# A change to a kernel

A Trainium2 kernel in raw Bass. Each change is traced through the code before it is run; then its result is given, and at the end why.

## The inputs

From the reference program:

~~~python
D_MODEL = 1024
BATCH = 1
SEQ = 256
DEPTH = 2
D_MIX = D_MODEL
HG_HEADS = 4
HG_DK = 64
HG_DV = 64
HG_QK = HG_HEADS * HG_DK
HG_W = HG_HEADS * HG_DV
GD_HEADS = 4
GD_DK = 128
GD_DV = 128
GD_QK = GD_HEADS * GD_DK
GD_W = GD_HEADS * GD_DV
RG_W = D_MIX - HG_W - GD_W
RG_BLOCKS = 4
RG_BD = RG_W // RG_BLOCKS
RG_C = 8.0
CONV_W = 4
D_FF = 2816
CHUNK = 64
EPS = 1e-6
SPLIT_SIZES = (HG_QK, HG_QK, HG_W, HG_W, GD_QK, GD_QK, GD_W, GD_W, GD_HEADS, GD_HEADS, RG_W, RG_W)
SPLIT_POINTS = tuple(int(p) for p in np.cumsum(SPLIT_SIZES)[:-1])
N_IN = int(sum(SPLIT_SIZES))
DEPTH_2 = 1
PLE_DIM = 256
RET_HEADS = 4
RET_QK_DIM = 256
RET_V_DIM = 512
RET_CHUNK = 128
RET_ROPE_BASE = 10000.0
DIL_GROUPS = ((128, 1), (512, 4), (2048, 16))
DIL_SLOTS = 8
DIL_HEAD_DIM = 64
DIL_BLOCK = 128
ROPE_THETA = 500000.0
ROPE_DIM = DIL_HEAD_DIM // 4
D_FF_2 = 4 * D_MODEL
RET_QK_W = RET_HEADS * RET_QK_DIM
RET_V_W = RET_HEADS * RET_V_DIM
DIL_HEADS = len(DIL_GROUPS) * DIL_SLOTS
def setup_inputs(seed=0):
    out = dict(first_inputs(seed))
    for name, value in second_inputs(seed + 1).items():
        if name != "x":
            out[name + "_2"] = value
    return out
def setup_inputs(seed=0):
    import zlib
    import numpy as np
    out = dict(_drawn_inputs(seed))
    spreads = {}
    factors = {'hg_norm_w': 4.696,
     'gd_norm_w': 3.373,
     'rg_br': 6.645,
     'rg_bi': 4.56,
     'norm_ffn2': 3.65,
     'b_gate_2': 8.0,
     'g_post_mix_2': 4.082,
     'g_pre_mlp_2': 12.963,
     'g_post_mlp_2': 19.656,
     'g_pre_ple_2': 33.549,
     'b_ple_gate_2': 64.0,
     'g_post_ple_2': 25.806}
    for name, (base, spread) in spreads.items():
        noise = np.random.default_rng([zlib.crc32(name.encode()), seed]).standard_normal(out[name].shape)
        drawn = base * np.exp(spread * noise) if base else spread * noise
        out[name] = jnp.asarray(drawn.astype(out[name].dtype))
    for name, factor in factors.items():
        out[name] = (out[name] * factor).astype(out[name].dtype)
    return out
~~~

## The kernel

This version passes the check below. Parts that the changes do not touch are left out, as marked.

~~~python
from contextlib import ExitStack
import numpy as np
import concourse.bass as bass
from concourse import mybir
ALU = mybir.AluOpType
ACT = mybir.ActivationFunctionType
AX = mybir.AxisListType
F32 = mybir.dt.float32
F32R = mybir.dt.float32r
I32 = mybir.dt.int32
P = 128
T = 256
NT = T // P
D = 1024
KD = D // P
# ... lines 16 to 18 left out
PANEL = KD * PC
EPS = 1e-6
LEVELS = [64, 32, 16, 8, 4, 2, 1]
HG_H, HG_D = 4, 64
GD_H, GD_D = 4, 128
HP = P // 2
GATES0 = 4 * 256 + 4 * 512
RGX0 = GATES0 + 2 * GD_H
RET_H, RET_QK, RET_V = 4, 256, 512
DIL_G, DIL_S, DIL_D = 3, 8, 64
DIL_HALF = DIL_D // 4 // 2
# ... lines 30 to 35 stand in the diff
        ("gd_norm_w", 2), ("gd_conv_w", 96), ("rg_conv_w", 16), ("rg_conv_b", 4), ("rg_br", 4),
        ("rg_bi", 4), ("rg_lambda", 4), ("dt_rows", 2), ("a_log_rows", 2)]
COL_AT = {}
NCOL = 0
for _name, _n in COLS:
    COL_AT[_name] = NCOL
    NCOL += _n
CONSTS = [("ident", P), ("head_ones", P), ("half_ident", HP),
# ... lines 44 to 89 left out
def build(nc, ap, out, stop_at=None):
    ctx = ExitStack()
    with ctx:
        def sb(name, shape, dt=F32):
            return ctx.enter_context(nc.sbuf_tensor(name, shape, dt))
        sems = {}
        def sem(name):
            if name not in sems:
                sems[name] = ctx.enter_context(nc.semaphore(name))
            return sems[name]
        raw = sb("raw", [P, RAW_SLOTS, PANEL])
        w_hi = sb("w_hi", [P, SPLIT_SLOTS, PANEL], F32R)
        w_lo = sb("w_lo", [P, SPLIT_SLOTS, PANEL], F32R)
# ... lines 103 to 105 left out
        op_lo = sb("op_lo", [P, OP_SLOTS, 2 * T], F32R)
        x = sb("x", [P, KD, T])
        u32 = sb("u32", [P, KD, T])
        sq = sb("sq", [P, KD, T])
        act_t = sb("act_t", [P, 2, 2 * T])
        hid = sb("hid", [P, 2, 2 * T])
        rstd = sb("rstd", [P, T])
# ... lines 113 to 121 left out
        acc = ctx.enter_context(nc.psum_tensor("acc", [P, KD * T], F32))
        colb = ctx.enter_context(nc.psum_tensor("colb", [P, 3, 2 * T], F32))
        aux = ctx.enter_context(nc.psum_tensor("aux", [P, 2 * T], F32))
        bank = [acc[:, 512 * i:512 * i + 512] for i in range(4)]
# ... lines 126 to 128 left out
        def c(name, i=0, n=1, rows=P):
            o = COL_AT[name] + i
            return cols[0:rows, o:o + n]
# ... lines 132 to 134 left out
        ident, ones, head_ones = k("ident", 0, P), one_row[:, :], k("head_ones", 0, P)
# ... lines 136 to 144 left out
        def bc(v, axis, n):
            s = list(v.shape)
            s.insert(axis, n)
            return v.unsqueeze(axis).broadcast_to(s)
# ... lines 149 to 219 left out
        schedule, panels, ops = [], [], []
        bank_users = []
        n_col = n_act = n_dve = n_row = 0
        count = {"norm": 0, "fill": 0, "x": 0, "normed": 0, "group": 0}
        early = [0, None]
        fresh = [False]
        n_scaled = [0]
        acc_reader = [None]
        def panel(src, kt, ncols, kind, xop, ready, **more):
            nonlocal n_col, n_act, n_dve, n_row
            r = dict(p=len(panels), src=src, kt=kt, nc=ncols, kind=kind, xop=xop, ready=ready, **more)
            if kind != "row" and early[0]:
                n_scaled[0] += 1
                r.update(xop=g_op(early[1]["ops"]), ready=[], gained=count["fill"] if early[0] == EARLY else None, scaled=n_scaled[0],
                         norm=count["norm"], fill=early[1], half=EARLY - early[0])
# ... lines 235 to 253 left out
        def wide(w, c0, ready, dst):
            nonlocal n_col, n_act
            for half in range(2):
                get = (lambda kk, half=half: u_op(4 * half + kk))
                r = dict(p=len(panels), src=w[:, 4 * half:4 * half + 4, c0:c0 + 2 * PC], kt=KD // 2, nc=2 * PC, kind="W",
                         xop=get, ready=ready, half=half, c=n_col, by="act", dst=dst)
# ... lines 260 to 279 left out
        def step(name, **more):
            schedule.append((name, dict(panel=len(panels), nx=count["x"], op=len(ops), **more)))
        def g_op(n_ops):
            def get(kk):
                return tuple(gained_chunk(t, n_ops, kk // 2)[:, kk % 2, :] for t in (op_hi, op_lo))
            return get
        def u_op(kk):
            return u_hi[:, kk, :], u_lo[:, kk, :]
        def fill(**more):
            count["fill"] += 1
            early[0] = EARLY
            early[1] = dict(n=count["fill"], panel=len(panels), ops=len(ops), **more)
# ... lines 292 to 298 stand in the diff
            n = norm_sum("x", "fill", gain=gain, at=at)
            f = fill(norm=n, gain=gain, at=at)
            return f
        def x_update(kind, **more):
            count["x"] += 1
            step("x_update", kind=kind, group=count["group"], **more)
            if kind in ("half", "whole"):
                acc_reader[0] = ("x_updated", 4 * count["x"])
            if kind == "post":
# ... lines 308 to 313 left out
        def op_tiles(r):
            def get(kk):
                s = r["r"] % OP_SLOTS
                return op_hi[:, s, T * kk:T * kk + T], op_lo[:, s, T * kk:T * kk + T]
# ... lines 318 to 320 left out
        def row_gemm_panel(w, i, r, first, last, base=None, woven=False):
            if r is not None:
                ready = [("op_ready", r["r"] + 1)]
                r["panel"] = len(panels)
                get = op_tiles(r)
            else:
                ready = base[0]
                get = (lambda kk, i=i: base[1](2 * i + kk))
            if first and acc_reader[0]:
                ready = ready + [acc_reader[0]]
# ... lines 331 to 357 left out
        def mixer(l):
            f = pre_norm("norm_mix", KD * l)
            w = kpn(ap["w_in"][l])
            ready = [("u_ready", 4 * f)]
# ... lines 362 to 445 left out
        def second_block():
# ... lines 447 to 564 left out
            for i in range(4):
                e = panel(kpn(ap["w_ple_gate_2"][0])[:, :, i * PC:(i + 1) * PC], KD, PC, "A", u_op,
                          [("u_ready", 4 * f)], by="act",
                          evac=("gate_bias", gate_t[:, 2 * i:2 * i + 2, :], "b_ple_gate_2", 2 * i, None))["n"]
            step("ple", evac=e)
            n = norm_sum("gated")
            x_update("post_gated", norm=n, gain="g_post_ple_2")
        if stop_at in (None, "first", "mix2", "mlp2"):
            second_block()
# ... lines 574 to 579 stand in the diff
        def col_bank_free(eng, n):
            by, done = bank_users[n]
            eng.wait_ge(sem(f"{by}_evac"), done)
        def bank_done(eng, r, b):
            if b < 3:
                eng.wait_ge(sem("acc_bank"), 3 * (r["group"] - 1) + b + 1)
            else:
                eng.wait_ge(sem("panel_used"), r["panel"])
# ... lines 588 to 595 left out
        def angles(eng, link, ang, turns, o, part, shift_turns, shift):
            magic = 12582912.0
            tt, ts = eng.tensor_tensor, eng.tensor_scalar
# ... lines 599 to 612 left out
        def _(sp):
# ... lines 614 to 617 left out
            for what, r in schedule:
                if what == "panel":
# ... lines 620 to 623 left out
                    if p >= RAW_SLOTS:
                        sp.wait_ge(sem("w_hi_ready"), p - RAW_SLOTS + 1)
                        sp.wait_ge(sem("w_lo_ready"), p - RAW_SLOTS + 1)
                    dst = raw[:, p % RAW_SLOTS, 0:r["kt"] * r["nc"]].rearrange("p (k n) -> p k n", k=r["kt"])
                    sp.dma_start(dst, r["src"]).then_inc(sem(f"raw_loaded{p % RAW_SLOTS}"), 16)
# ... lines 629 to 632 left out
        def _(pool):
            chain = [0]
            tt, ts = pool.tensor_tensor, pool.tensor_scalar
            def link(ins):
                chain[0] += 1
                ins.then_inc(sem("pool_chain"), 1)
                pool.wait_ge(sem("pool_chain"), chain[0])
            def gate_rows(r):
                pool.wait_ge(sem("gates_rcp"), r["l"] + 1)
                log1p(pool, link, gt[5], gt[4], gt[6], gt[7])
                ts(gt[5], gt[5], 1.0, None, ALU.mult).then_inc(sem("gates_log1p"), 1)
# ... lines 644 to 666 left out
            def rope(r):
                pool.wait_ge(sem("ret_sincos"), 1)
                pool.wait_ge(sem("act_evac"), r["evac"])
# ... lines 670 to 693 left out
            run = {"gate_rows": gate_rows, "rg_scan": rg_scan, "ret_tables": ret_tables, "rope": rope, "dil_tables": dil_tables,
# ... lines 695 to 699 left out
        def _(pe):
            def mm(o, a, b, start=True, stop=True):
                return pe.matmul(o, a, b, start=start, stop=stop, skip_group_check=True)
            def row_part(r, part):
                wh = split_view(w_hi, r).rearrange("p (k n) -> p k n", k=r["kt"])
                wl = split_view(w_lo, r).rearrange("p (k n) -> p k n", k=r["kt"])
                op_ready = dict(r["ready"]).get("op_ready")
                if part == 1:
                    pe.wait_ge(sem("w_lo_ready"), r["p"] + 1)
                if part == 2 and op_ready:
                    pe.wait_ge(sem("op_ready"), op_ready)
                for kk in range(r["kt"]):
                    xh, xl = r["xop"](kk)
                    for m in range(KD):
# ... lines 714 to 719 stand in the diff
                for name, v in r["ready"]:
# ... lines 721 to 727 stand in the diff
                wh = split_view(w_hi, r).rearrange("p (k n) -> p k n", k=r["kt"])
                wl = split_view(w_lo, r).rearrange("p (k n) -> p k n", k=r["kt"])
                if r["kind"] == "row" and r["last"]:
                    pe.wait_ge(sem("w_lo_ready"), p + 1)
                    if op_ready:
                        pe.wait_ge(sem("op_ready"), op_ready)
                    for b in range(4):
                        for kk in range(r["kt"]):
                            xh, xl = r["xop"](kk)
                            for m in (2 * b, 2 * b + 1):
                                o, m_ = acc[:, T * m:T * m + T], slice(P * m, P * m + P)
# ... lines 739 to 746 stand in the diff
                    for part in range(1 if r["woven"] else 3):
                        last = row_part(r, part)
                    if r["woven"]:
                        return
                elif r["kind"] == "P":
                    pe.wait_ge(sem("w_lo_ready"), p + 1)
                    pe.wait_ge(sem("op_ready"), op_ready)
                    for i, o in enumerate([colb[:, (r["c"] + i) % 3, :] for i in range(3)] + [aux[:, :]]):
                        if i < 3:
                            col_bank_free(pe, r["c"] + i - 3)
                        else:
                            pe.wait_ge(sem("rstd_ready"), r["norm"])
                        for m in range(2):
                            for kk in range(2):
                                xh, xl = r["xop"](kk)
# ... lines 762 to 764 left out
                        if i < 3:
                            last.then_inc(sem("p_bank"), 1)
                elif r["kind"] == "W":
                    for ms in ((0, 1),) if r["half"] == 0 else ((0,), (1,)):
                        for part in range(3):
                            if part == 2:
                                pe.wait_ge(sem("w_lo_ready"), p + 1)
                            for m in ms:
                                if r["half"] == 0 and part == 0:
                                    col_bank_free(pe, r["c"] + m - 3)
                                o, m_ = colb[:, (r["c"] + m) % 3, :], slice(P * m, P * m + P)
                                for kk in range(r["kt"]):
                                    xh, xl = r["xop"](kk)
                                    last = mm(o, (xh, xl, xh)[part][:, m_], (wh, wh, wl)[part][:, kk, :],
                                              r["half"] == 0 and part == 0 and kk == 0,
                                              r["half"] == 1 and part == 2 and kk == r["kt"] - 1)
# ... lines 781 to 807 stand in the diff
                last.then_inc(sem("norm_parts"), 1)
            def parts_sum(r):
                pe.wait_ge(sem("parts_copied"), r["fill"]["n"] - 1)
                mm(aux[:, T:2 * T], ones, rstd[:, :]).then_inc(sem("norm_summed"), 1)
            def norm_sum(r):
                if r["next"] == "fill" and r["n"] > 1:
# ... lines 814 to 819 stand in the diff
                    last = mm(aux[:, 0:T], ones, sq[:, kk, :], kk == 0, kk == KD - 1)
                last.then_inc(sem("norm_summed"), 1)
            def gd_ss(r):
                l = r["l"]
                pe.wait_ge(sem("gd_sq"), 4 * l + 4)
                for i in range(8):
                    last = mm(acc[:, T * i:T * i + T], ones, sq[:, i, :])
# ... lines 827 to 857 left out
            def gd_x0(r):
                l = r["l"]
                for j in range(NT):
                    pe.wait_ge(sem("gd_x"), 2 * l + j + 1)
                    for h in range(GD_H):
                        for b in halves:
                            at = slice(HP * h, HP * h + HP)
                            last = mm(bank[j][b, at], xx[b, j, 1, at], ident[b, b])
                    last.then_inc(sem("gd_x0"), 1)
            def gd_y(r):
                l, i = r["l"], r["i"]
                for j in range(NT):
# ... lines 870 to 872 left out
                    for h in range(GD_H):
                        at = slice(HP * h, HP * h + HP)
# ... lines 875 to 880 left out
            def gd_z(r):
                l, i = r["l"], r["i"]
                for j in range(NT):
# ... lines 884 to 888 left out
                    for h in range(GD_H):
                        at, at2 = slice(HP * h, HP * h + HP), slice(HP * (4 + h), HP * (5 + h))
# ... lines 891 to 899 left out
            def hg_level(r):
                l, n = r["l"], r["n"]
                if n == 0:
                    pe.wait_ge(sem("act_evac"), r["evac"])
# ... lines 904 to 913 left out
                for i in range(4 if n else 0):
                    ch, at, o = i // 2, P * (i % 2), slice(HP * i, HP * i + HP)
# ... lines 916 to 950 left out
                        last.then_inc(sem("panel_used"), 1)
# ... lines 952 to 992 left out
                    pe.wait_ge(sem("act_evac"), r["evac"])
# ... lines 994 to 1027 left out
            def dil(r):
                pe.wait_ge(sem("dil_turn_copied"), 12)
                pe.wait_ge(sem("act_evac"), r["evac"])
# ... lines 1031 to 1050 left out
                def values(a):
# ... lines 1052 to 1054 left out
                    for j in range(NT):
                        at = 2 * DIL_D * (a % 4) + DIL_D * j
# ... lines 1057 to 1083 left out
            run = {"panel": gemm, "norm_sum": norm_sum, "gd_ss": gd_ss, "rg_gates": rg_gates,
# ... lines 1085 to 1092 left out
        def _(act):
            chain = [0]
            def link(ins):
                chain[0] += 1
                ins.then_inc(sem("act_chain"), 1)
                act.wait_ge(sem("act_chain"), chain[0])
            def split_hi(r):
                p = r["p"]
                act.wait_ge(sem(f"raw_loaded{p % RAW_SLOTS}"), 16 * (p // RAW_SLOTS + 1))
                if p >= SPLIT_SLOTS:
                    act.wait_ge(sem("panel_used"), p - SPLIT_SLOTS + 1)
                act.activation(split_view(w_hi, r), raw[:, p % RAW_SLOTS, 0:r["kt"] * r["nc"]], ACT.Copy)\
                    .then_inc(sem("w_hi_ready"), 1)
            n_hi = [0]
            def split_hi_to(p):
                while n_hi[0] <= min(p, n_panels - 1):
                    split_hi(panels[n_hi[0]])
                    n_hi[0] += 1
# ... lines 1111 to 1115 left out
            def wide_out(r):
# ... lines 1117 to 1121 left out
                for m in range(NT):
                    if m == 0:
                        act.wait_ge(sem("wide_first"), n_wide[0])
                    else:
                        act.wait_ge(sem("panel_used"), r["p"] + 1)
                    act.activation(r["dst"][:, m, :], colb[:, (r["c"] + m) % 3, :], ACT.Copy).then_inc(sem("act_evac"), 1)
            def panel(r):
                split_hi_to(r["p"] + 1)
                if r.get("scaled"):
                    split_hi_to(r["p"] + 2)
                    if r["half"] == 0:
                        fill(r["fill"])
                if r["kind"] == "W":
# ... lines 1135 to 1147 stand in the diff
                if r.get("scaled"):
                    act.wait_ge(sem("scaled"), r["scaled"])
                else:
                    act.wait_ge(sem("panel_used"), r["p"] + 1)
                src = colb[:, r["c"] % 3, :]
                src2 = src.rearrange("p (a b) -> p a b", b=T)
                what = r["evac"]
                if what[0] == "silu_h":
                    act_t_free(what[1])
# ... lines 1157 to 1160 left out
                elif what[0] == "tap":
                    act.activation(what[1], src2, ACT.Copy)
                    for t in range(2):
                        ins = act.activation(what[2][:, t, :], src2[:, t, :], ACT.Copy, scale=c("gd_conv_w", what[3] + t))
                elif what[0] == "gate_bias":
                    if what[4] is not None and what[4] >= 2:
                        act.wait_ge(sem("ya_gated"), what[4] - 1)
                    for m in range(2):
                        dst = what[1] if len(what[1].shape) == 3 else what[1].rearrange("p (a b) -> p a b", b=T)
                        ins = act.activation(dst[:, m, :], src2[:, m, :], ACT.Sigmoid, bias=c(what[2], what[3] + m))
                else:
# ... lines 1172 to 1177 stand in the diff
                link(act.activation(o, s, ACT.Ln, bias=bias_eps, scale=scale))
                return act.activation(o, o, ACT.Exp, scale=-0.5, bias=b2)
            def norm_sum(r):
                def chunk(b):
                    if r["x"] == 0:
                        act.wait_ge(sem(f"x_loaded{b}"), 16)
                        act.wait_ge(sem("cols_loaded"), 16)
                    else:
                        act.wait_ge(sem("x_updated"), 4 * (r["x"] - 1) + b + 1)
                def high(b):
                    chunk(b)
                    if b == 3:
                        act.wait_ge(sem("panel_used"), r["panel"])
# ... lines 1191 to 1193 left out
                    ins.then_inc(sem("g_hi_ready"), 1)
                def square(b):
                    s = slice(2 * b, 2 * b + 2)
                    if r["src"] == "x":
                        chunk(b)
                        src = x[:, s, :]
                    elif r["src"] == "acc":
                        bank_done(act, r, b)
                        src = bank[b].rearrange("p (a t) -> p a t", t=T)
                    else:
# ... lines 1204 to 1209 stand in the diff
                        if r["next"] == "fill":
                            high(b)
                    if r["next"] == "fill":
                        split_hi_to(r["panel"])
                    ln_exp_tables()
                    act.wait_ge(sem("norm_summed"), r["n"])
# ... lines 1216 to 1221 stand in the diff
                split_hi_to(r["panel"] + 1)
                for b in (1, 2, 3):
                    square(b)
                ln_exp_tables()
                split_hi_to(r["panel"] + 2)
                act.wait_ge(sem("norm_parts"), r["fill"])
                act.activation(rstd[:, :], aux[:, 0:T], ACT.Copy).then_inc(sem("parts_copied"), 1)
                act.wait_ge(sem("norm_summed"), r["n"])
                rstd_from(rstd[:, :], aux[:, T:2 * T], 1.0 / (32 * D)).then_inc(sem("rstd_ready"), 1)
            def fill(r):
                for i in range(4):
                    act.wait_ge(sem("u32_ready"), 4 * (r["n"] - 1) + i + 1)
                    act.activation(u_hi[:, 2 * i:2 * i + 2, :], u32[:, 2 * i:2 * i + 2, :], ACT.Copy)\
                        .then_inc(sem("u_hi_ready"), 1)
            def op_hi_(r):
# ... lines 1237 to 1239 left out
                if r["r"] >= OP_SLOTS:
                    act.wait_ge(sem("panel_used"), ops[r["r"] - OP_SLOTS]["panel"] + 1)
                src = r["src"]
                if isinstance(src, tuple):
                    src = u32[:, 2 * src[1]:2 * src[1] + 2, :].rearrange("p a b -> p (a b)")
                act.activation(op_hi[:, r["r"] % OP_SLOTS, :], src, ACT.Copy).then_inc(sem("op_hi_ready"), 1)
# ... lines 1246 to 1250 left out
            def gate_rows(r):
# ... lines 1252 to 1256 left out
            def gd_conv(r):
# ... lines 1258 to 1261 left out
                if i < 4:
                    act.wait_ge(sem("gd_silu"), 6 * l + i + 1)
                    act.activation(sq[:, s, :], qkv[:, s, :], ACT.Square).then_inc(sem("gd_sq"), 1)
            def gd_ss(r):
# ... lines 1266 to 1269 left out
                act.activation(flat, acc[:, :], ACT.Ln, bias=bias_eps).then_inc(sem("gd_ss_read"), 1)
# ... lines 1271 to 1309 left out
            def gd_reset(l, j):
                yl4 = yl[:, j, :].rearrange("p (h t) -> p h t", t=HP)
                act.activation(yl4, bc(k("half_ident", 0, HP), 1, 4), ACT.Copy).then_inc(sem("gd_reset"), 1)
# ... lines 1313 to 1342 left out
            def hg_out(r):
# ... lines 1344 to 1351 left out
                for n in range(3):
                    act.wait_ge(sem("gd_turned"), 3 * l + n + 1)
                    dst = vtok[:, n, :] if n < 2 else ktok.rearrange("p a b -> p (a b)")
                    act.activation(dst, aux[:, :], ACT.Copy).then_inc(sem("gd_tok"), 1)
            def gd_chunks(r):
                l = r["l"]
                act.wait_ge(sem("hg_sum"), l + 1)
                rstd_from(hrs, tail(l)[1], 1.0 / HG_D).then_inc(sem("hg_rstd"), 1)
                act.wait_ge(sem("gd_state"), l + 1)
                act.activation(st.rearrange("p a b -> p (a b)"), tail(l)[0], ACT.Copy).then_inc(sem("gd_state_copied"), 1)
            def gd_norm(r):
                l = r["l"]
                for i in range(2):
                    s = slice(2 * i, 2 * i + 2)
                    act.wait_ge(sem("gd_o"), 2 * l + i + 1)
                    src = tail(l)[(2, 0)[i]].rearrange("p (a t) -> p a t", t=T)
                    act.activation(sq[:, 4 + 2 * i:6 + 2 * i, :], src, ACT.Square).then_inc(sem("gd_osq"), 1)
# ... lines 1369 to 1377 left out
            def ret_values(r):
# ... lines 1379 to 1382 left out
                if h >= 2:
                    act.wait_ge(sem("op_ready"), r["op"] - 2)
                link(act.activation(ry[h % 2].rearrange("p a b -> p (a b)"), colb[:, 0:2, :].rearrange("p a b -> p (a b)"), ACT.Copy))
                act.activation(sq[:, 0:4, :], ry[h % 2], ACT.Square).then_inc(sem("ret_sq"), 1)
            def ret_norm(r):
# ... lines 1388 to 1391 left out
                rstd_from(rstd[:, :], colb[:, 2, 0:T], 1.0 / RET_V).then_inc(sem("ret_r_ready"), 1)
# ... lines 1393 to 1395 left out
            def dil_turn(r):
                i = r["i"]
                act.wait_ge(sem("dil_turned"), i + 1)
                dst = (qt if i < 6 else kt_)[:, 2 * (i % 6):2 * (i % 6) + 2, :]
                act.activation(dst, aux[:, :].rearrange("p (a b) -> p a b", b=T), ACT.Copy).then_inc(sem("dil_turn_copied"), 1)
            def dil(r):
                def weights(a):
                    act.wait_ge(sem("dil_max"), a + 1)
                    d = ds_[a % 4]
                    for j in range(NT):
                        at, n = (0, 3 * P) if j == 0 else (3 * P, 6 * P)
# ... lines 1407 to 1421 left out
            run = {"panel": panel, "norm_sum": norm_sum, "op_hi": op_hi_, "setup": setup, "gate_rows": gate_rows,
# ... lines 1423 to 1432 left out
        def _(dve):
            chain = [0]
            def link(ins):
                chain[0] += 1
                ins.then_inc(sem("dve_chain"), 1)
                dve.wait_ge(sem("dve_chain"), chain[0])
            normed = [0]
            tt, ts, stt = dve.tensor_tensor, dve.tensor_scalar, dve.scalar_tensor_tensor
            def split_lo(r):
                p = r["p"]
                dve.wait_ge(sem("w_hi_ready"), p + 1)
# ... lines 1444 to 1451 stand in the diff
                split_lo_to(r["p"] + (0 if r.get("next_later") else 1))
                if r.get("scaled") and r["half"] == 0:
                    split_lo_to(r["p"] + 2)
                    fill(r["fill"])
                if r["kind"] in ("row", "W", "P"):
                    return
                src = colb[:, r["c"] % 3, :]
                if r.get("scaled"):
                    dve.wait_ge(sem("rstd_ready"), r["norm"])
                if r.get("scaled") or r["by"] == "dve":
                    dve.wait_ge(sem("panel_used"), r["p"] + 1)
                if r.get("scaled"):
                    s = src[:, 0:T * max(r["nc"] // P, 1)].rearrange("p (a t) -> p a t", t=T)
                    tt(s, s, bc(rstd[:, :], 1, r["nc"] // P), ALU.mult).then_inc(sem("scaled"), 1)
# ... lines 1466 to 1470 left out
                what = r["evac"]
                if what[0] == "h":
                    n = what[1]
                    dve.wait_ge(sem("act_evac"), what[2])
                    if n >= 2:
                        dve.wait_ge(sem("op_hi_ready"), n - 1)
                        dve.wait_ge(sem("op_ready"), n - 1)
                    tt(hid[:, n % 2, :], act_t[:, n % 2, :], src, ALU.mult).then_inc(sem("dve_evac"), 1)
                else:
                    dve.tensor_copy(what[1], src[0:what[3], 0:T]).then_inc(sem("dve_evac"), 1)
                    dve.wait_ge(sem("dve_evac"), r["n"])
            def relu2(r):
                dve.wait_ge(sem("act_evac"), r["evac"])
                n = r["r"]
                dve.wait_ge(sem("op_hi_ready"), n - 1)
                dve.wait_ge(sem("op_ready"), n - 1)
                tt(hid[:, n % 2, :], act_t[:, n % 2, :], act_t[:, n % 2, :], ALU.mult).then_inc(sem("hid_ready"), 1)
            def op_lo_(r):
                r = r["r"]
                dve.wait_ge(sem("op_hi_ready"), r["r"] + 1)
                src = r["src"]
                if isinstance(src, tuple):
                    src = u32[:, 2 * src[1]:2 * src[1] + 2, :].rearrange("p a b -> p (a b)")
                s = r["r"] % OP_SLOTS
                tt(op_lo[:, s, :], src, op_hi[:, s, :].bitcast(F32), ALU.subtract).then_inc(sem("op_ready"), 1)
            def g_lo_(r, b):
                dve.wait_ge(sem("g_hi_ready"), 4 * (r["n"] - 1) + b + 1)
                hi, lo = gained_chunk(op_hi, r["op"], b), gained_chunk(op_lo, r["op"], b)
                for t in range(2):
                    ins = stt(lo[:, t, :], x[:, 2 * b + t, :], c(r["gain"], r["at"] + 2 * b + t), hi[:, t, :].bitcast(F32),
                              ALU.mult, ALU.subtract)
                ins.then_inc(sem("gained"), 1)
            def gained(r):
                for b in range(4):
                    if r["nx"] == 0:
                        dve.wait_ge(sem(f"x_loaded{b}"), 16)
                        g_lo_(r, b)
# ... lines 1508 to 1515 stand in the diff
            def fill(r):
                dve.wait_ge(sem("rstd_ready"), r["norm"])
                dve.wait_ge(sem("panel_used"), r["panel"])
                for i in range(4):
                    for kk in (2 * i, 2 * i + 1):
                        ins = stt(u32[:, kk, :], x[:, kk, :], c(r["gain"], r["at"] + kk), rstd[:, :], ALU.mult, ALU.mult)
                    ins.then_inc(sem("u32_ready"), 1)
                for i in range(4):
                    dve.wait_ge(sem("u_hi_ready"), 4 * (r["n"] - 1) + i + 1)
# ... lines 1525 to 1530 stand in the diff
                    if r["kind"] in ("half", "whole"):
                        bank_done(dve, r, b)
                        ins = stt(x[:, s, :], bank[b].rearrange("p (a t) -> p a t", t=T),
                                  0.5 if r["kind"] == "half" else 1.0, x[:, s, :], ALU.mult, ALU.add)
                    elif r["kind"] == "final":
                        for i in (2 * b, 2 * b + 1):
# ... lines 1537 to 1551 stand in the diff
                        ins = stt(u32[:, i, :], gate_t[:, i, :], c(r["gain"], i), rstd[:, :], ALU.mult, ALU.mult)
                    link(ins)
                update[0] = chunk
                if not r["gained"]:
                    for b in range(4):
                        chunk(b)
            def setup(r):
                lam = c("rg_lambda", 0, 4)
                link(ts(small[:, 36:40], lam, -1.0, None, ALU.mult))
# ... lines 1561 to 1583 left out
            def gate_rows(r):
# ... lines 1585 to 1588 left out
                ts(g[2], g[0], c("dt_rows", l, 1, 8), None, ALU.add).then_inc(sem("gates_z"), 1)
# ... lines 1590 to 1593 left out
            def gate_cum(r):
# ... lines 1595 to 1605 left out
                stt(gates_c[:, :], g[1], k("sel_beta", 0, 1, 8), g[7], ALU.mult, ALU.add).then_inc(sem("gates_ready"), 1)
# ... lines 1607 to 1630 left out
            def rg_conv(r):
                l = r["l"]
                dve.wait_ge(sem("act_evac"), r["evac"])
                conv("rg_xc", xc, rg_in, lambda tap, t: c("rg_conv_w", 8 * l + 2 * tap + t), range(4), lambda t: c("rg_conv_b", 2 * l + t))
            def gd_conv(r):
                l, i = r["l"], r["i"]
                dve.wait_ge(sem("act_evac"), r["evac"])
# ... lines 1638 to 1652 left out
                dve.wait_ge(sem("act_evac"), r["evac"])
# ... lines 1654 to 1691 left out
                dve.wait_ge(sem("act_evac"), r["evac"])
# ... lines 1693 to 1699 left out
                dve.wait_ge(sem("act_evac"), r["evac"])
# ... lines 1701 to 1784 left out
                    dve.wait_ge(sem("act_evac"), r["evac"])
# ... lines 1786 to 1803 left out
            def ya_(r):
                dve.wait_ge(sem("panel_used"), r["panel"])
                dve.tensor_copy(ya.rearrange("p a b -> p (a b)"), acc[:, :]).then_inc(sem("ya_ready"), 1)
                dve.wait_ge(sem("ya_ready"), 1)
            def dil_rope(r):
                i = r["i"]
                dve.wait_ge(sem("dil_sincos"), 1)
                dve.wait_ge(sem("act_evac"), r["evac"])
# ... lines 1812 to 1825 left out
            def dil(r):
# ... lines 1827 to 1837 left out
                for p in range(DIL_S // 2):
                    for u in range(3):
                        i = 3 * p + u
                        dve.wait_ge(sem("dil_scores"), i + 1)
                        for par in range(2):
                            if p >= 2 and u == 0:
                                dve.wait_ge(sem("dil_p_turned"), 2 * (p - 2) + par + 1)
                            n, at = sum(v[3] for v in dil_units[u]), dil_units[u][0][4]
# ... lines 1846 to 1849 left out
                    for a in (2 * p, 2 * p + 1):
# ... lines 1851 to 1853 left out
                        ts(dneg[:, 2 * a:2 * a + 2], dmax[:, 2 * a:2 * a + 2], -1.0, None, ALU.mult).then_inc(sem("dil_max"), 1)
# ... lines 1855 to 1857 left out
            def dil_end(r):
                dve.wait_ge(sem("dil_o_turned"), 1)
                for i in range(2):
                    dve.tensor_copy(u32[:, 2 * i:2 * i + 2, :].rearrange("p a b -> p (a b)"), bank[i]).then_inc(sem("dil_ot"), 1)
                dve.wait_ge(sem("dil_ot"), 2)
            def gate_ya(r):
                i = r["i"]
                dve.wait_ge(sem("act_evac"), r["evac"])
                s = ya[:, 2 * i:2 * i + 2, :].rearrange("p a b -> p (a b)")
                tt(s, s, act_t[:, i % 2, :], ALU.mult).then_inc(sem("ya_gated"), 1)
            def yb_(r):
                dve.wait_ge(sem("panel_used"), r["panel"])
# ... lines 1870 to 1872 left out
            def mixed(r):
                i = r["i"]
                s = slice(2 * i, 2 * i + 2)
                dve.wait_ge(sem("act_evac"), r["evac"])
# ... lines 1877 to 1879 left out
                if i < 2:
                    dve.wait_ge(sem("op_hi_ready"), r["dil_op"])
                    dve.wait_ge(sem("op_ready"), r["dil_op"])
                tt(u32[:, s, :], yb[:, s, :], ya[:, s, :], ALU.add).then_inc(sem("mixed_ready"), 1)
            def ple(r):
                dve.wait_ge(sem("act_evac"), r["evac"])
                for b in range(4):
# ... lines 1887 to 1893 stand in the diff
                   "ret_scores": ret_scores, "ret_norm": ret_norm, "ya": ya_,
                   "dil_rope": dil_rope, "dil": dil, "gate_ya": gate_ya, "mixed": mixed, "yb": yb_, "dil_end": dil_end,
                   "ple": ple, "relu2": relu2, "setup": setup, "setup_rest": setup_rest, "gate_rcp": gate_rcp,
                   "gate_cum": gate_cum}
            dve.memset(bias_eps, EPS)
            dve.memset(bias_lndk, float(np.log(GD_D ** -0.5)))
            dve.memset(one_row[:, :], 1.0).then_inc(sem("ones_set"), 1)
            dve.wait_ge(sem("cols_loaded"), 16)
            for what, r in schedule:
# ... lines 1903 to 1945 left out
~~~

## The check

Each version is built for the chip and then run in the instruction-level simulator with its race detector on. The run must end, and the outputs must be finite and agree with the reference within bounds. A version can fail by a data race, a semaphore race, a deadlock, NaN or inf, wrong values, a read of memory that it has not written, or a refusal by the build. The simulator fills memory that was never written with NaN and refuses most reads of bytes that still belong to an earlier tile. The race detector takes semaphore waits and drains, with what follows from them, as order. Queue order serves between TensorE's matmuls and transposes, except in the row-tile case below; on another engine it does not order a compute instruction's write after an earlier compute instruction's read, whatever the distance. It also counts as data races, when nothing orders them, two engines on one PSUM bank and 32-partition quadrant, reads included; two matmuls from different row tiles of one tiling mode into one bank and quadrant; and two Pool instructions in which different Q7 cores both read or both write the same 16 partitions, the cores being counted from each operand's start partition. A wait on an engine's compute instruction covers its earlier compute instructions. Most reads of SBUF or PSUM bytes last written under another tensor's name are refused, padding included.

## Change 1, to the kernel above

~~~diff
--- before.py
+++ after.py
@@ -30,6 +30,7 @@
 RAW_SLOTS, SPLIT_SLOTS, OP_SLOTS = 3, 2, 4
 AHEAD = ("gd_ss", "spread")
 EARLY = 2
+SUM_LAG = {"acc": 1, "x": 2}
 COLS = [("norm_ffn1", 16), ("norm_mix", 16), ("norm_ffn2", 16), ("norm_final", 8), ("g_pre_mix_2", 8),
         ("g_post_mix_2", 8), ("g_pre_mlp_2", 8), ("g_post_mlp_2", 8), ("g_pre_ple_2", 8),
         ("g_post_ple_2", 8), ("b_gate_2", 16), ("b_ple_gate_2", 8), ("hg_lb", 4), ("hg_norm_w", 2),
@@ -292,7 +293,7 @@
             return count["fill"]
         def norm_sum(src, next_="x_update", **more):
             count["norm"] += 1
-            step("norm_sum", n=count["norm"], src=src, x=count["x"], group=count["group"], next=next_, fill=count["fill"], **more)
+            step("norm_sum", n=count["norm"], src=src, x=count["x"], group=count["group"], next=next_, fill=count["fill"], inside=0, **more)
             return count["norm"]
         def pre_norm(gain, at):
             step("gained", gain=gain, at=at, n=count["fill"] + 1)
@@ -574,6 +575,24 @@
         for i, (what, r) in enumerate(schedule):
             if what == "x_update":
                 r["gained"] = next((w for w, _ in schedule[i + 1:] if w in ("gained", "norm_sum")), None) == "gained"
+        n_inside, last_row, last_x = 0, None, None
+        for what, r in schedule:
+            if what == "x_update":
+                last_x = r
+            if what == "panel":
+                if r["kind"] == "row" and r["last"]:
+                    last_row = r
+                    r["sums"] = None
+                if r.get("gained") and last_x and last_x["kind"] not in ("half", "whole"):
+                    before = panels[r["p"] - 1]
+                    r["by_chunk"] = True
+                    if before["kind"] != "P":
+                        r["pair"] = panels[r["p"] + 1]
+                        r["pair"]["paired"] = True
+            if what == "norm_sum" and r["next"] == "x_update" and r["src"] in SUM_LAG:
+                n_inside += 1
+                r["inside"] = n_inside
+                last_row["sums"] = r
         n_x, n_panels = count["x"], len(panels)
         def split_view(t, r):
             return t[:, r["p"] % SPLIT_SLOTS, 0:r["kt"] * r["nc"]]
@@ -714,6 +733,31 @@
                         last = mm(acc[:, T * m:T * m + T], (wh, wl, wh)[part][:, kk, P * m:P * m + P], (xh, xh, xl)[part],
                                   r["first"] and part == 0 and kk == 0 and m % 2 == 0, False)
                 return last
+            def col_part(r, part, b, stop=False):
+                w = split_view((w_hi, w_hi, w_lo)[part], r).rearrange("p (k n) -> p k n", k=r["kt"])
+                u_ready = dict(r["ready"]).get("u_ready")
+                if part == 2 and b == 0:
+                    pe.wait_ge(sem("w_lo_ready"), r["p"] + 1)
+                if part == 1 and b == 1 and r.get("half") == 1 and r["norm"] > 1:
+                    parts_sum(r)
+                if r.get("gained") and part < 2:
+                    pe.wait_ge(sem(("g_hi_ready", "gained")[part]), 4 * (r["gained"] - 1) + b + 1)
+                if u_ready and part < 2:
+                    pe.wait_ge(sem(("u_hi_ready", "u_ready")[part]), u_ready - 3 + b)
+                for kk in (2 * b, 2 * b + 1):
+                    xh, xl = r["xop"](kk)
+                    xo = (xh, xl, xh)[part]
+                    for m in range(max(r["nc"] // P, 1)):
+                        o, m_ = colb[:, r["c"] % 3, T * m:T * m + T], slice(P * m, P * m + P)
+                        pair = (w[:, kk, m_], xo) if r["kind"] == "A" else (xo[:, m_], w[:, kk, :])
+                        last = mm(o, *pair, part == 0 and kk == 0 and m == 0, stop and kk == 2 * b + 1)
+                return last
+            def strips(r, b):
+                pe.wait_ge(sem("sq_ready"), 4 * (r["n"] - 1) + b + 1)
+                for kk in (2 * b, 2 * b + 1):
+                    g = slice(32 * (kk % 4), 32 * (kk % 4) + 32)
+                    last = mm(aux[g, 0:T], ones[:, 0:32], sq[:, kk, :], kk < 4, kk >= 2)
+                return last
             def gemm(r):
                 p = r["p"]
                 late = ("u_ready", "op_ready")
@@ -721,7 +765,7 @@
                     if name not in late:
                         pe.wait_ge(sem(name), v)
                 ready = dict(r["ready"])
-                u_ready, op_ready = ready.get("u_ready"), ready.get("op_ready")
+                op_ready = ready.get("op_ready")
                 if r["kind"] not in ("row", "W", "P") and r["c"] >= 3:
                     col_bank_free(pe, r["c"] - 3)
                 pe.wait_ge(sem("w_hi_ready"), p + 1)
@@ -739,8 +783,10 @@
                                 mm(o, wh[:, kk, m_], xh, r["first"] and kk == 0 and m % 2 == 0, False)
                                 mm(o, wh[:, kk, m_], xl, False, False)
                                 last = mm(o, wl[:, kk, m_], xh, False, kk == r["kt"] - 1)
-                        if b < 3:
-                            last.then_inc(sem("acc_bank"), 1)
+                        last.then_inc(sem("acc_bank" if b < 3 else "panel_used"), 1)
+                        if r["sums"] and SUM_LAG[r["sums"]["src"]] <= b < 3:
+                            strips(r["sums"], b - SUM_LAG[r["sums"]["src"]])
+                    return
                 elif r["kind"] == "row":
                     if op_ready:
                         pe.wait_ge(sem("op_hi_ready"), op_ready)
@@ -781,27 +827,30 @@
                         if ms == (0,):
                             last.then_inc(sem("wide_first"), 1)
                 else:
-                    for part in (0, 2, 1) if r.get("gained") or r.get("fresh") else (0, 1, 2):
-                        if part == 2:
-                            pe.wait_ge(sem("w_lo_ready"), p + 1)
-                        for kk in range(r["kt"]):
-                            xh, xl = r["xop"](kk)
-                            if part == 1 and kk == 2 and r.get("half") == 1 and r["norm"] > 1:
-                                parts_sum(r)
-                            if kk % 2 == 0 and r.get("gained") and part < 2:
-                                pe.wait_ge(sem(("g_hi_ready", "gained")[part]), 4 * (r["gained"] - 1) + kk // 2 + 1)
-                            if kk % 2 == 0 and u_ready and part < 2:
-                                pe.wait_ge(sem(("u_hi_ready", "u_ready")[part]), u_ready - 3 + kk // 2)
-                            w, xo = (wh, wh, wl)[part][:, kk, :], (xh, xl, xh)[part]
-                            for m in range(max(r["nc"] // P, 1)):
-                                o, m_ = colb[:, r["c"] % 3, T * m:T * m + T], slice(P * m, P * m + P)
-                                pair = (w[:, m_], xo) if r["kind"] == "A" else (xo[:, m_], w)
-                                last = mm(o, *pair, part == 0 and kk == 0 and m == 0, part > 0 and kk == r["kt"] - 1)
+                    if r.get("by_chunk"):
+                        for b in range(4):
+                            col_part(r, 0, b)
+                            col_part(r, 2, b)
+                            if r.get("pair"):
+                                if b == 0:
+                                    col_bank_free(pe, r["pair"]["c"] - 3)
+                                    pe.wait_ge(sem("w_hi_ready"), p + 2)
+                                col_part(r["pair"], 0, b)
+                        order = (1,)
+                    elif r.get("paired"):
+                        order = (1, 2)
+                    else:
+                        order = (0, 2, 1) if r.get("gained") or r.get("fresh") else (0, 1, 2)
+                    for part in order:
+                        for b in range(r["kt"] // 2):
+                            last = col_part(r, part, b, part == order[-1] and b == r["kt"] // 2 - 1)
                 last.then_inc(sem("panel_used"), 1)
                 if r.get("gained") and r["norm"] > 1:
                     parts(r)
             def parts(r):
                 pe.wait_ge(sem("sq_ready"), 4 * r["norm"])
+                if panels[r["p"] - 1]["kind"] == "P":
+                    pe.wait_ge(sem("act_evac"), panels[r["p"] - 1]["n"])
                 for kk in range(KD):
                     g = slice(32 * (kk % 4), 32 * (kk % 4) + 32)
                     last = mm(aux[g, 0:T], ones[:, 0:32], sq[:, kk, :], kk < 4, kk >= 4)
@@ -814,6 +863,17 @@
                     return
                 if r["n"] == 1:
                     pe.wait_ge(sem("ones_set"), 1)
+                if r["inside"]:
+                    for b in range(3 - SUM_LAG[r["src"]], 3):
+                        last = strips(r, b)
+                    last.then_inc(sem("sum_parts"), 1)
+                    pe.wait_ge(sem("sum_copied"), r["inside"])
+                    mm(aux[:, T:2 * T], ones, rstd[:, :], True, False)
+                    pe.wait_ge(sem("sq_ready"), 4 * r["n"])
+                    for kk in (6, 7):
+                        last = mm(aux[:, T:2 * T], ones, sq[:, kk, :], False, kk == 7)
+                    last.then_inc(sem("norm_summed"), 1)
+                    return
                 for kk in range(KD):
                     if kk % 2 == 0:
                         pe.wait_ge(sem("sq_ready"), 4 * (r["n"] - 1) + kk // 2 + 1)
@@ -1135,13 +1195,10 @@
                     wide_out(r)
                     return
                 if r["kind"] == "P":
-                    for i in range(4):
-                        if i < 3:
-                            act.wait_ge(sem("p_bank"), i + 1)
-                        else:
-                            act.wait_ge(sem("panel_used"), r["p"] + 1)
+                    for i in range(3):
+                        act.wait_ge(sem("p_bank"), i + 1)
                         act.activation(r["dst"][:, 2 * i:2 * i + 2, :].rearrange("p a b -> p (a b)"),
-                                       colb[:, (r["c"] + i) % 3, :] if i < 3 else aux[:, :], ACT.Copy).then_inc(sem("act_evac"), 1)
+                                       colb[:, (r["c"] + i) % 3, :], ACT.Copy).then_inc(sem("act_evac"), 1)
                     return
                 if r["kind"] == "row" or r["by"] != "act":
                     return
@@ -1172,6 +1229,9 @@
                     fn = {"copy": ACT.Copy, "gelu": ACT.Gelu_apprx_tanh, "sigmoid": ACT.Sigmoid, "silu": ACT.Silu}[what[0]]
                     ins = act.activation(what[1], src2, fn)
                 ins.then_inc(sem("act_evac"), 1)
+            def resident_end(r):
+                act.wait_ge(sem("panel_used"), r["p"] + 1)
+                act.activation(r["dst"][:, 6:8, :].rearrange("p a b -> p (a b)"), aux[:, :], ACT.Copy).then_inc(sem("act_evac"), 1)
             def ln_exp_tables():
                 act.preload_act_table_set("natural_log_exp_and_others")
             def rstd_from(o, s, scale, b2=0.0):
@@ -1204,6 +1264,15 @@
                         act.wait_ge(sem("gated_ready"), b + 1)
                         src = gate_t[:, s, :]
                     act.activation(sq[:, s, :], src, ACT.Square).then_inc(sem("sq_ready"), 1)
+                if r["inside"]:
+                    ln_exp_tables()
+                    for b in range(4):
+                        square(b)
+                    act.wait_ge(sem("norm_summed"), r["n"])
+                    rstd_from(rstd[:, :], aux[:, T:2 * T], 1.0 / D).then_inc(sem("rstd_ready"), 1)
+                    if panels[r["panel"]].get("pair"):
+                        split_hi_to(r["panel"] + 1)
+                    return
                 if r["next"] != "fill" or r["n"] == 1:
                     for b in range(4):
                         square(b)
@@ -1216,6 +1285,8 @@
                     rstd_from(rstd[:, :], aux[:, 0:T], 1.0 / D).then_inc(sem("rstd_ready"), 1)
                     return
                 high(0)
+                if panels[r["panel"] - 1]["kind"] == "P":
+                    resident_end(panels[r["panel"] - 1])
                 square(0)
                 for b in (1, 2, 3):
                     high(b)
@@ -1444,8 +1515,8 @@
                 tt(split_view(w_lo, r), raw[:, p % RAW_SLOTS, 0:r["kt"] * r["nc"]],
                    split_view(w_hi, r).bitcast(F32), ALU.subtract).then_inc(sem("w_lo_ready"), 1)
             n_lo = [0]
-            def split_lo_to(p):
-                while n_lo[0] <= min(p, n_panels - 1) and not panels[n_lo[0]].get("gained"):
+            def split_lo_to(p, gained_too=False):
+                while n_lo[0] <= min(p, n_panels - 1) and (gained_too or not panels[n_lo[0]].get("gained")):
                     split_lo(panels[n_lo[0]])
                     n_lo[0] += 1
             def panel(r):
@@ -1508,8 +1579,7 @@
                     else:
                         update[0](b)
                     if b == (0 if r["nx"] else 3):
-                        split_lo(panels[n_lo[0]])
-                        n_lo[0] += 1
+                        split_lo_to(r["panel"], True)
                 if r["nx"]:
                     for b in range(4):
                         g_lo_(r, b)
@@ -1525,6 +1595,10 @@
                     s = slice(2 * i, 2 * i + 2)
                     tt(u_lo[:, s, :], u32[:, s, :], u_hi[:, s, :].bitcast(F32), ALU.subtract).then_inc(sem("u_ready"), 1)
             update = [None]
+            def norm_sum(r):
+                if r["inside"]:
+                    dve.wait_ge(sem("sum_parts"), r["inside"])
+                    ts(rstd[:, :], aux[:, 0:T], 1.0 / 32, None, ALU.mult).then_inc(sem("sum_copied"), 1)
             def x_update(r):
                 def chunk(b):
                     s = slice(2 * b, 2 * b + 2)
@@ -1537,15 +1611,23 @@
                             ins = stt(x[:, i, :], x[:, i, :], c("norm_final", i), rstd[:, :], ALU.mult, ALU.mult)
                     else:
                         if r["kind"] == "post":
-                            for i in (2 * b, 2 * b + 1):
-                                ins = stt(u32[:, i, :], acc[:, T * i:T * i + T], c(r["gain"], i), rstd[:, :], ALU.mult, ALU.mult)
-                            normed[0] += 1
-                            ins.then_inc(sem("acc_normed"), 1)
-                            dve.wait_ge(sem("acc_normed"), normed[0])
+                            dve.wait_ge(sem("acc_normed"), at + b + 1)
+                            link(tt(u32[:, s, :], u32[:, s, :], bc(rstd[:, :], 1, 2), ALU.mult))
                         ins = tt(x[:, s, :], x[:, s, :], u32[:, s, :], ALU.add)
                     ins.then_inc(sem("x_updated"), 1)
                     dve.wait_ge(sem("x_updated"), 4 * (r["nx"] - 1) + b + 1)
+                at = normed[0]
+                if r["kind"] == "post":
+                    normed[0] += 4
+                    for i in range(KD):
+                        if i % 2 == 0:
+                            dve.wait_ge(sem("sq_ready"), 4 * (r["norm"] - 1) + i // 2 + 1)
+                        ins = ts(u32[:, i, :], acc[:, T * i:T * i + T], c(r["gain"], i), None, ALU.mult)
+                        if i % 2:
+                            ins.then_inc(sem("acc_normed"), 1)
                 if r["kind"] not in ("half", "whole"):
+                    if r["gained"] and panels[r["panel"] - 1]["kind"] != "P":
+                        split_lo_to(r["panel"], True)
                     dve.wait_ge(sem("rstd_ready"), r["norm"])
                 if r["kind"] == "post_gated":
                     for i in range(KD):
@@ -1887,7 +1969,7 @@
                     g = gate_t[:, 2 * b:2 * b + 2, :].rearrange("p a b -> p (a b)")
                     tt(g, g, ple_e[:, 2 * b:2 * b + 2, :].rearrange("p a b -> p (a b)"), ALU.mult)\
                         .then_inc(sem("gated_ready"), 1)
-            run = {"panel": panel, "op_lo": op_lo_, "gained": gained, "x_update": x_update, "gate_rows": gate_rows,
+            run = {"panel": panel, "norm_sum": norm_sum, "op_lo": op_lo_, "gained": gained, "x_update": x_update, "gate_rows": gate_rows,
                    "rg_conv": rg_conv, "gd_conv": gd_conv, "gd_ss": gd_ss, "rg_scan": rg_scan, "rg_end": rg_end,
                    "spread": spread, "gd_scores": gd_scores, "gd_y": gd_y, "hg_log": hg_log, "hg_cum": hg_cum, "hg_first": hg_first, "split_ahead": split_ahead, "hg_exponents": hg_exponents,
                    "hg_level": hg_level, "hg_out": hg_out, "gd_chunks": gd_chunks, "gd_out": gd_out,
~~~

### Trace

1. The hunks, in order.
 - `SUM_LAG` is added, and `inside=0` is put in each norm step.
 - A schedule pass sets `sums`, `by_chunk`, `pair`, `paired` and `inside`.
 - PE gains `col_part` (`colb`, `g_hi_ready`, `gained`, `w_lo_ready`) and `strips` (`aux[g,0:T]`, `sq`).
 - The last row panel increments `panel_used` in its own loop, issues strips, and returns.
 - Column panels use chunk order, and `parts` waits on `act_evac` after a P panel.
 - PE `norm_sum` gets an inside branch (`sum_parts`, `sum_copied`, `aux[:,T:2T]`).
 - ACT evacuates three P banks in the panel, and `resident_end` does the `aux` quarter later. ACT `norm_sum` gets an inside branch.
 - DVE gets `split_lo_to(..., True)`, a `norm_sum` writing `rstd`, and a post update that first puts gain times `acc` in `u32`.

2. Strip coverage. For "acc" the lag is 1: in the row loop b=1 gives strips(0) and b=2 gives strips(1); `range(3 - SUM_LAG...,3)` gives strip 2. For "x" the lag is 2: b=2 gives strips(0), and 1 and 2 follow. Either way kk 0..5 are issued once each. kk 0..3 start quadrants 0..3, while kk 4 and 5 add in quadrants 0 and 1. Per the Trainium skill's PSUM page, a starting matmul clears bits over the bank and only the quadrants it writes, so the four starts do not disturb each other. All 128 partitions of `aux[:,0:T]` are written.

3. Arithmetic of the sum. Each quadrant holds its column sum in 32 equal rows. DVE scales by 1/32, and `ones` over 128 rows gives 4 x 32 x S/32, the sum of kk 0..5. kk 6 and 7 then accumulate with start False into the columns just started. Scale `1.0 / D` is right; the older fill path keeps `1.0/(32*D)` because ACT copies there unscaled. Starting `aux[:,T:2T]` clears bits for the bank, but `aux[:,0:T]` is already copied (`sum_copied`) and is not accumulated further.

4. Does waiting inside the row gemm deadlock? For acc, strips(0) waits on `sq_ready` 4(n-1)+1; ACT's `square(0)` waits on `acc_bank` 3(g-1)+1, incremented after bank 0, before the strip. ACT's row step does `split_hi_to(p+1)`, needing `panel_used` p, which panel p-1 gave. Square 3 waits on `panel_used` from b=3, after which PE blocks only in `norm_sum`. For x, strips(0) at b=2 needs DVE's chunk 0, which needs bank 0 alone. The x update before an inside norm is not deferred, because its next marker is `norm_sum`, not `gained`. Steps of the second block between the last row and its norm are left out; the P panel's own wait on `rstd_ready` for `r["norm"]` fits its standing after the norm.

5. `panel_used` in the row loop: b=3 increments once and the new `return` skips the common increment. `acc_bank` still gets three. Counts stay as before.

6. Is `aux` hit too early? Strips follow `sq_ready`, which covers ACT's earlier `aux` reads. DVE reads after `sum_parts`; PE writes again only after `sum_copied`. ACT reads after `norm_summed`. The P panel's `aux` write waits on `rstd_ready`. No shown pair of engines meets in that bank unordered.

7. Does DVE overwrite `rstd` under a reader? Earlier scaling ends in `scaled`, and `fill` in `u32_ready`; ACT waits on both before its squares, and `sq_ready` goes through PE to `sum_parts`. PE reads the partial in `rstd` before `norm_summed`, and ACT rewrites it after. The chain covers same-engine write-after-read too.

8. P's late quarter. ACT takes three banks, so `act_evac` rises by 3, and `resident_end` adds the fourth in the fill norm. It sits behind `high(0)`, which needs x chunk 0 from DVE, which needs the already available `rstd`. `panel_used` of P does not depend on ACT's fourth copy. The next `aux` write is `parts`, which waits on P's `n`. Whether `n` is the fourth count lies in left-out code.

9. Chunked panel p and pair p+1. PE runs p parts 0 and 2 at b=0, then waits on `w_hi_ready` p+2. ACT splits p+1 at the end of the inside norm (`split_hi_to(r["panel"] + 1)`), needing `panel_used` p; the row is finished. Its raw slot needs the lows of p-2 only. Low p: DVE `split_lo_to(r["panel"], True)` runs in `x_update`, before its `rstd` wait and before chunk updates. No cycle.

10. Flags and order of the pair. Pair part 0 starts bank c+1 once; `col_bank_free` precedes it. Its own gemm runs (1, 2), accumulating. Part 1 b=1 still calls `parts_sum`, after p's `parts`. Low p+1 comes from DVE's panel(p) step, ahead of its `rstd_ready` wait, so PE is not held. For p, parts 0 and 2 per chunk and then 1 sum to the same three products. `kt`=8 gives four chunks and kk 0..7. `g_hi_ready` at b=3 needs `high(3)`, waiting on `panel_used` p: met without p itself.

11. Is p+1 surely a column panel? `EARLY` is 2 and the second early panel carries half 1. The second block's panel order is left out; nothing shown contradicts it.

12. `split_lo_to(panel, True)` in `gained`: if low p is done, the loop is empty; in the half case it splits up to p, as before. At nx=0 panel 0 is split at b=3.

13. Post update. `ts` on chunk b waits on `sq_ready` b, so ACT has finished that `acc` bank and PE before it. `u32` writes move earlier: ACT's `op_hi` reads precede its squares, and DVE's `op_lo` reads precede `op_ready`, which PE waits on before bank 0 ends. Values: chunk 0 waits `acc_normed` at+1, chunk 3 at+4. `link` covers the in-place multiply before the add, and `x_updated` is awaited after. `at` is taken before 4 is added, so deferred chunks keep their own base. Rows reusing `acc` have its readers done once `acc_normed` fires.

14. Operands: `ts` has one PSUM tensor and a pointer scalar; `bc(rstd,1,2)` matches [P,2,T]. `panels[r["panel"]]` exists in the full run.

15. No fault follows from the printed lines. The riskiest access is the early strip write to `aux` inside the row gemm, closed by `strips`' `sq_ready` wait, with `sum_copied` closing the DVE read. Left-out second-block order leaves some risk, mainly of deadlock. The forecast is a pass.

Verdict before the run: it passes the check (chance of passing: 77 in 100).

### Result

The version passed the check. It also gave the right result on a Trainium2 chip.

## Why change 1 passed

A near version failed with a data race:

~~~text
PsumBankConflict: PSUM bank conflict (core 0): DVE READ(acc) and the earlier Activation READ(acc) both use PSUM bank 3, partitions 0-31, and nothing orders them: the earlier instruction is Activation instruction #822 and engine DVE is only synchronized with Activation instructions through #821.
Prior Instruction I-18861 : ACT Activation wait:S[panel_used]>=234 out=[dt.float32@sq_set+1536:[[2048, 128], [1, 512]]] in=[dt.float32@acc_set+1536:[[2048, 128], [1, 512]], 0, 1, 0] func=ActivationFunctionType.Square  update:S[sq_ready]++1
[cut]
~~~

From that version to this one:

~~~diff
--- before.py
+++ after.py
@@ -590,8 +590,4 @@
                         r["pair"] = panels[r["p"] + 1]
                         r["pair"]["paired"] = True
-            if what == "norm_sum":
-                last_sum = r
-            if what == "x_update" and r["kind"] == "post":
-                r["sums"] = last_sum
             if what == "norm_sum" and r["next"] == "x_update" and r["src"] in SUM_LAG:
                 n_inside += 1
@@ -1626,5 +1622,5 @@
                     for i in range(KD):
                         if i % 2 == 0:
-                            bank_done(dve, r["sums"], i // 2)
+                            dve.wait_ge(sem("sq_ready"), 4 * (r["norm"] - 1) + i // 2 + 1)
                         ins = ts(u32[:, i, :], acc[:, T * i:T * i + T], c(r["gain"], i), None, ALU.mult)
                         if i % 2:
~~~

The place most likely to break is the early half of the post update. DVE now computes `ts(u32[:, i, :], acc[:, T * i:T * i + T], c(r["gain"], i), None, ALU.mult)` before `rstd` is ready, while ACT may still be squaring `acc` bank 3; DVE's earlier wait on `sum_parts` already puts it after the squares of banks 0 to 2. The check counts two engines on one PSUM bank and quadrant as a race, reads included, and the Trainium skill's PSUM page reports that ScalarE-read with VectorE-read raises the collision on the chip.

The line that keeps it right is `dve.wait_ge(sem("sq_ready"), 4 * (r["norm"] - 1) + i // 2 + 1)`. ACT's square of bank b carries that increment, so DVE opens bank b only after ACT has read it. The square in turn follows `bank_done(act, r, b)`, so the matmuls are covered too.

The near version had `bank_done(dve, r["sums"], i // 2)` there. That line orders DVE after PE's matmuls into the bank, not after ACT's square of that bank. The `sum_parts` wait covers the squares of banks 0 to 2, but at bank 3 both readers start on the same `panel_used`. The message names the pair: a DVE read of `acc` and ACT instruction #822, a Square of `acc` at offset 1536 (bank 3) waiting on `panel_used`, with DVE synchronized only through #821.

The trace in hindsight. Step 13 decided it: the `ts` on chunk b waits on `sq_ready` b, "so ACT has finished that `acc` bank and PE before it". That is the order the near version lacked at bank 3.

Step 15 ranks the early strip write to `aux` as the riskiest access; the near version broke instead at the `acc` read of step 13, which the trace had closed.

Steps 4, 8 and 11 rested partly on left-out lines: the second block's step order, P's `n`, and whether p+1 is a column panel. The pass settles these doubts for the simulator, and the correct chip result agrees.

To carry over. When a read of a PSUM bank is moved earlier, check that it is ordered with the other engine's read of that bank and quadrant, in one direction or the other, and not only after the matmul that filled it; reads by two engines released by the same matmul completion, when nothing else orders them, count as a race.
